# A change to a kernel

A Trainium2 kernel in Tile for eight cores. Each change is traced through the code before it is run; then its result is given, and at the end why.

## The inputs

From the reference program:

~~~python
D_MODEL = 1024
BATCH = 1
SEQ = 512
DEPTH = 1
N_BRANCH = 3
POOL_WINDOWS = (2, 4, 8, 16)
POOL_WIDTH = D_MODEL // 2
POOL_GROUP = POOL_WIDTH // len(POOL_WINDOWS)
CONV_WIDTH = D_MODEL // 2
CONV_K = 3
HEAD_DIM = 64
ATTN_GROUPS = ((128, 1), (512, 4), (2048, 16))
HEADS_PER_GROUP = 4
N_HEADS = HEADS_PER_GROUP * len(ATTN_GROUPS)
ATTN_WIDTH = N_HEADS * HEAD_DIM
ATTN_OUT = HEADS_PER_GROUP * HEAD_DIM
ATTN_BLOCK = 128
D_FF = 4 * D_MODEL
EPS = 1e-6
MASK_VALUE = -1e30
OFF_POOL = 0
OFF_CONV_B = OFF_POOL + POOL_WIDTH
OFF_CONV_C = OFF_CONV_B + CONV_WIDTH
OFF_CONV_X = OFF_CONV_C + CONV_WIDTH
OFF_Q = OFF_CONV_X + CONV_WIDTH
OFF_K = OFF_Q + ATTN_WIDTH
OFF_V = OFF_K + ATTN_WIDTH
OFF_GATE = OFF_V + ATTN_WIDTH
IN_COLS = OFF_GATE + N_BRANCH * D_MODEL
kernel_name = "hybrid_pool_conv_dilated_attn_block"
_drawn_inputs = setup_float32
def setup_float32(seed: int = 0) -> dict:
    key = jax.random.key(0)
    ks = jax.random.split(key, 17)
    L, D = DEPTH, D_MODEL
    def nrm(k, shape, fan_in):
        return jax.random.normal(k, shape, jnp.float32) * (fan_in ** -0.5)
    def gain(k, shape):
        return 1.0 + 0.02 * jax.random.normal(k, shape, jnp.float32)
    return {
        "x": jax.random.normal(ks[0], (BATCH, SEQ, D), jnp.float32),
        "norm_mix": gain(ks[1], (L, D)),
        "w_in": nrm(ks[2], (L, D, IN_COLS), D),
        "b_gate": 0.01 * jax.random.normal(ks[3], (L, N_BRANCH * D), jnp.float32),
        "pool_mix": nrm(ks[4], (L, len(POOL_WINDOWS), POOL_GROUP, POOL_GROUP), POOL_GROUP),
        "pool_scale": gain(ks[5], (L, POOL_WIDTH)),
        "conv_w": nrm(ks[6], (L, CONV_K, CONV_WIDTH), CONV_K),
        "q_gain": gain(ks[7], (L, HEAD_DIM)),
        "k_gain": gain(ks[8], (L, HEAD_DIM)),
        "w_pool_up": nrm(ks[9], (L, POOL_WIDTH, D), POOL_WIDTH),
        "w_conv_out": nrm(ks[10], (L, CONV_WIDTH, D), CONV_WIDTH),
        "w_attn_up": nrm(ks[11], (L, ATTN_OUT, D), ATTN_OUT),
        "w_o": nrm(ks[12], (L, D, D), D),
        "norm_mlp": gain(ks[13], (L, D)),
        "w_ff1": nrm(ks[14], (L, D, D_FF), D),
        "w_ff2": nrm(ks[15], (L, D_FF, D), D_FF),
    }
def setup_float32(seed=0):
    import zlib
    import numpy as np
    out = dict(_drawn_inputs(seed))
    spreads = {}
    factors = {'norm_mix': 2.752,
     'b_gate': 21.853,
     'pool_scale': 28.255,
     'q_gain': 30.061,
     'k_gain': 30.652,
     'norm_mlp': 12.317}
    for name, (base, spread) in spreads.items():
        noise = np.random.default_rng([zlib.crc32(name.encode()), seed]).standard_normal(out[name].shape)
        drawn = base * np.exp(spread * noise) if base else spread * noise
        out[name] = __import__('jax').numpy.asarray(drawn.astype(out[name].dtype))
    for name, factor in factors.items():
        out[name] = (out[name] * factor).astype(out[name].dtype)
    return out
def setup_inputs():
    return {k: jnp.asarray(v).astype(jnp.bfloat16) for k, v in setup_float32(0).items()}
~~~

## The kernel

This version passes the check below.

~~~python
import ml_dtypes
import numpy as np
import concourse.bass as bass
from concourse import mybir
BF = mybir.dt.bfloat16
F32 = mybir.dt.float32
F16 = mybir.dt.float16
ALU = mybir.AluOpType
AF = mybir.ActivationFunctionType
AX = mybir.AxisListType
ET = mybir.EngineType
GROUPS = [list(range(8))]
ALL = ("core_a", "core_b", "hbm")
NEG = -1e30
EPS = 1e-6
def input_shard_spec():
    return {
        "conv_w": (None, None, ALL),
        "w_pool_up": (None, None, ALL),
        "w_conv_out": (None, None, ALL),
        "w_attn_up": (None, None, ALL),
        "w_o": (None, None, ALL),
        "w_ff1": (None, None, ALL),
        "w_ff2": (None, None, ALL),
    }
def _constants():
    bf = ml_dtypes.bfloat16
    ident = np.eye(128, dtype=np.float32)
    l = np.arange(128)
    dl = l[:, None] - l[None, :]
    def m0(drho):
        rel = 4 * dl + drho
        return np.where((rel >= 0) & (rel <= 128), 0.0, NEG)
    m1 = np.where(dl >= 0, 0.0, NEG)
    m2 = np.where((dl >= 0) & (dl % 4 == 0), 0.0, NEG)
    msk = np.zeros((2, 128, 2, 6, 128))
    for p in range(2):
        for r in range(2):
            for k in range(2):
                msk[p, :, r, k] = m0(r - k)
                msk[p, :, r, 2 + k] = m0(2 * p - 2 * (1 - p) + r - k)
            msk[p, :, r, 4] = m1
            msk[p, :, r, 5] = m2
    band = np.zeros((4, 128, 288), np.float32)
    for g in range(4):
        w = 2 ** (g + 1)
        s = np.arange(128)[:, None]
        t = np.arange(144)[None, :]
        inw = (t - s >= 0) & (t - s < w)
        first = inw / np.minimum(t + 1, w)
        rest = inw / w
        d = (t == s) * 1.0
        band[g, :, :144] = first - d
        band[g, :, 144:] = rest - d
    return ident.astype(bf), msk.reshape(2, 128, 1536).astype(bf), band.astype(bf)
def kernel(tc, ins, outs):
    nc = tc.nc
    out = outs[0]
    c_id, c_msk, c_band = (nc.inline_tensor(a, name=f"const{i}") for i, a in enumerate(_constants()))
    with (
        tc.sbuf_pool(name="w", bufs=1) as wp,
        tc.sbuf_pool(name="work", bufs=2) as sp,
        tc.psum_pool(name="mm", bufs=4) as pm,
        tc.psum_pool(name="tp", bufs=2) as pt,
        tc.psum_pool(name="sc", bufs=1) as ps,
    ):
        manual = tc.manual_schedule(engines={ET.PE, ET.Activation, ET.DVE, ET.Pool, ET.SP})
        manual.__enter__()
        ident = wp.tile([128, 128], BF, name="ident")
        nc.scalar.dma_start(out=ident[:], in_=c_id[:, :])
        vnm = wp.tile([8, 128], BF, name="vnm")
        nc.gpsimd.dma_start(out=vnm[:], in_=ins["norm_mix"][0].rearrange("(a p) -> a p", p=128))
        warm = wp.tile([128, 512], BF, name="warm")
        nc.vector.memset(warm[:], 0.0)
        epst = wp.tile([128, 1], F32, name="epst")
        nc.vector.memset(epst[:], EPS)
        scr = wp.tile([128, 1], F32, name="scr")
        nc.scalar.activation(scr[:], epst[:], AF.Sqrt)
        xr = ins["x"][0].rearrange("(l rho) d -> rho l d", rho=4)
        x_t = {}
        for r in range(2):
            for p in range(2):
                x_t[r, p] = wp.tile([128, 1024], BF, name=f"x{r}{p}")
                nc.sync.dma_start(out=x_t[r, p][:], in_=xr[2 * p + r])
        pid = nc.sync.partition_id()
        wiq = ins["w_in"][0].rearrange("(a p) n -> p a n", p=128)
        j = pid // 2
        par = pid % 2
        wq = wp.tile([128, 8, 9, 64], BF, name="wq")
        wcb = wp.tile([128, 8, 2, 64], BF, name="wcb")
        wxp = wp.tile([128, 8, 2, 64], BF, name="wxp")
        def head(base, g, slot):
            off = base + g * 256 + j * 64
            nc.sync.dma_start(out=wq[:, :, slot, :], in_=wiq[:, :, bass.ds(off, 64)])
        for base, g, slot in (
            (2816, 0, 0), (2816, 1, 1), (2816, 2, 2), (2048, 0, 3), (2048, 1, 4), (2048, 2, 5),
        ):
            head(base, g, slot)
        msk = wp.tile([128, 2, 768], BF, name="msk")
        nc.sync.dma_start(out=msk[:], in_=c_msk[bass.ds(par, 1)].rearrange("o p (r f) -> (o p) r f", r=2))
        nc.sync.dma_start(out=wxp[:, :, 0, :], in_=wiq[:, :, bass.ds(1536 + pid * 64, 64)])
        nc.sync.dma_start(out=wxp[:, :, 1, :], in_=wiq[:, :, bass.ds(pid * 64, 64)])
        nc.sync.dma_start(out=wcb[:, :, 0, :], in_=wiq[:, :, bass.ds(1024 + pid * 64, 64)])
        nc.sync.dma_start(out=wcb[:, :, 1, :], in_=wiq[:, :, bass.ds(512 + pid * 64, 64)])
        for base, g, slot in ((3584, 0, 6), (3584, 1, 7), (3584, 2, 8)):
            head(base, g, slot)
        band = wp.tile([128, 288], BF, name="band")
        nc.sync.dma_start(out=band[:], in_=c_band[bass.ds(j, 1)].rearrange("o p f -> (o p) f"))
        wg = wp.tile([128, 3, 8, 128], BF, name="wg")
        for e in range(3):
            nc.sync.dma_start(out=wg[:, e], in_=wiq[:, :, bass.ds(4352 + e * 1024 + pid * 128, 128)])
        mix = wp.tile([128, 4, 128], BF, name="mix")
        nc.sync.dma_start(out=mix[:], in_=ins["pool_mix"][0].rearrange("g c d -> c g d"))
        pup = wp.tile([128, 4, 128], BF, name="pup")
        nc.sync.dma_start(out=pup[:], in_=ins["w_pool_up"][0].rearrange("(g p) n -> p g n", p=128))
        wpc = wp.tile([128, 8, 128], BF, name="wpc")
        nc.sync.dma_start(out=wpc[64:128], in_=ins["w_conv_out"][0].rearrange("(a p) n -> p a n", p=64))
        wat = wp.tile([128, 4, 128], BF, name="wat")
        for h in range(2):
            nc.sync.dma_start(out=wat[64 * h : 64 * h + 64], in_=ins["w_attn_up"][0].rearrange("(a p) n -> p a n", p=64))
        wo = wp.tile([128, 8, 128], BF, name="wo")
        nc.sync.dma_start(out=wo[:], in_=ins["w_o"][0].rearrange("(a p) n -> p a n", p=128))
        vec = wp.tile([32, 128], BF, name="vec")
        nc.gpsimd.memset(vec[:], 0.0)
        pid_g = nc.gpsimd.partition_id()
        for h in range(2):
            nc.gpsimd.dma_start(out=vec[26:27, 64 * h : 64 * h + 64], in_=ins["q_gain"][:, :])
            nc.gpsimd.dma_start(out=vec[27:28, 64 * h : 64 * h + 64], in_=ins["k_gain"][:, :])
        nc.gpsimd.dma_start(out=vec[16:20, :], in_=ins["pool_scale"][0].rearrange("(a p) -> a p", p=128))
        nc.gpsimd.dma_start(out=vec[23:26, 0:64], in_=ins["conv_w"][0])
        nmlp = ins["norm_mlp"][0].rearrange("(a p) -> a p", p=128)
        nc.gpsimd.dma_start(out=vec[8:9, :], in_=nmlp[bass.ds(pid_g, 1), :])
        bg = ins["b_gate"][0].rearrange("(e n) -> e n", e=3)
        nc.gpsimd.dma_start(out=vec[20:23, :], in_=bg[:, bass.ds(pid_g * 128, 128)])
        pid_v = nc.vector.partition_id()
        par_v = pid_v % 2
        pid_a = nc.scalar.partition_id()
        par_a = pid_a % 2
        ones = wp.tile([128, 1], BF, name="ones")
        nc.vector.memset(ones[:], 1.0)
        ident2 = wp.tile([128, 128], BF, name="ident2")
        nc.vector.tensor_scalar(ident2[:], ident[:], 2.0, None, ALU.mult)
        idh = wp.tile([128, 128], F16, name="idh")
        nc.vector.tensor_copy(idh[:], ident[:])
        ue = wp.tile([64, 6, 128], BF, name="ue")
        nc.vector.memset(ue[:, 0:2, 0:1], 0.0)
        w1 = [wp.tile([128, 8, 256], BF, name=f"w1{h}") for h in range(2)]
        w1s = ins["w_ff1"][0].rearrange("(a p) n -> p a n", p=128)
        nc.sync.dma_start(out=w1[0][:], in_=w1s[:, :, 0:256])
        w2 = [wp.tile([128, 8, 2, 128], BF, name=f"w2{h}") for h in range(2)]
        w2s = ins["w_ff2"][0].rearrange("(r h p a) n -> h p r (a n)", r=8, h=2, a=2)
        def late(dst, src, mark):
            nc.gpsimd.memset(mark, 0.0)
            nc.sync.dma_start(out=dst, in_=src)
        pcs = wp.tile([128, 2, 2, 128], BF, name="pcs")
        pca = [wp.tile([128, 8, 256], BF, name=f"pca{r}") for r in range(2)]
        ys = [wp.tile([128, 128], BF, name=f"ys{r}") for r in range(2)]
        ya = [wp.tile([128, 8, 128], BF, name=f"ya{r}") for r in range(2)]
        ms = [wp.tile([128, 256], BF, name=f"ms{r}") for r in range(2)]
        ma = [wp.tile([128, 8, 256], BF, name=f"ma{r}") for r in range(2)]
        x1s = [wp.tile([128, 256], BF, name=f"x1s{r}") for r in range(2)]
        x1g = [wp.tile([128, 256], BF, name=f"x1g{r}") for r in range(2)]
        x1a = [wp.tile([128, 8, 256], BF, name=f"x1a{r}") for r in range(2)]
        sss = [wp.tile([128, 2], F32, name=f"sss{r}") for r in range(2)]
        ssa = [wp.tile([128, 8, 2], F32, name=f"ssa{r}") for r in range(2)]
        hid = [[wp.tile([128, 256], BF, name=f"hid{r}{m}") for m in range(4)] for r in range(2)]
        hida = [[wp.tile([128, 8, 256], BF, name=f"hida{r}{m}") for m in range(4)] for r in range(2)]
        fin = [wp.tile([128, 128], BF, name=f"fin{t}") for t in range(4)]
        fo = [wp.tile([128, 8, 128], BF, name=f"fo{t}") for t in range(4)]
        x1t = [wp.tile([128, 2, 128], BF, name=f"x1t{r}") for r in range(2)]
        shared = [*pca, *ya, *ma, *x1a, *ssa, *sum(hida, []), *fo]
        with tc.collective(replica_groups=GROUPS, shared_outs=[t[:] for t in shared], sems=27) as cc:
            sems = iter(cc.sems)
            def send(dst, src, **kw):
                s = next(sems)
                n = cc.remote_dma_broadcast_einops(dst, src, remote_sem=s, **kw)
                cc.wait_inc(s, n, acquire=[dst])
            AG = dict(repeat="R p f -> S p R f")
            mm = nc.tensor.matmul
            wps0 = pm.tile([128, 512], F32, name="wps0", tag="mm")
            def keep_warm(n, cols=256):
                for i in range(n):
                    mm(wps0[:, 0:cols], lhsT=warm[:, 0:128], rhs=warm[:, 0:cols], start=True, stop=True, skip_group_check=True)
            keep_warm(6, 512)
            vnp = pt.tile([128, 8], BF, name="vnp", tag="tp")
            nc.tensor.transpose(vnp[:], vnm[:], ident[0:8, 0:8])
            gmix = wp.tile([128, 8], F32, name="gmix")
            nc.vector.tensor_copy(gmix[:], vnp[:])
            hT = [wp.tile([128, 8, 2, 128], BF, name=f"hT{r}") for r in range(2)]
            ss4 = wp.tile([128, 2, 2], F32, name="ss4")
            for r in range(2):
                for p in range(2):
                    x = x_t[r, p]
                    sq = sp.tile([128, 1024], BF, name="sq")
                    nc.scalar.activation(sq[:], x[:], AF.Square, accum_out=ss4[:, p, r : r + 1])
            for r in range(2):
                for p in range(2):
                    x = x_t[r, p]
                    n = 8 if r == 0 else 6
                    tp = pt.tile([128, 8, 128], BF, name="tp", tag="tp")
                    tpb = tp if n == 8 else pm.tile([128, 8, 128], BF, name="tpb", tag="mm")
                    for k in range(8):
                        nc.tensor.transpose((tp if k < n else tpb)[:, k, :], x[:, 128 * k : 128 * k + 128], ident[:])
                    if r + p:
                        keep_warm(2)
                    slot = bass.ds(par_v if p == 0 else 1 - par_v, 1)
                    nc.vector.tensor_tensor(
                        hT[r][:, 0:n, slot, :].rearrange("p k o f -> p k (o f)"), tp[:, 0:n], gmix[:, 0:n].unsqueeze(2).to_broadcast([128, n, 128]), ALU.mult
                    )
                    slot = bass.ds(par_a if p == 0 else 1 - par_a, 1)
                    for k in range(n, 8):
                        nc.scalar.activation(hT[r][:, k, slot, :].rearrange("p o f -> p (o f)"), tpb[:, k], AF.Copy, scale=gmix[:, k : k + 1])
            pid_t = nc.tensor.partition_id()
            ms4 = wp.tile([128, 4], F32, name="ms4")
            nc.vector.tensor_scalar(ms4[:], ss4[:].rearrange("p a b -> p (a b)"), 1.0 / 1024, EPS, ALU.mult, ALU.add)
            rt4 = wp.tile([128, 4], F32, name="rt4")
            ebo = wp.tile([128, 4], F32, name="ebo")
            rxo = wp.tile([128, 4], F32, name="rxo")
            rx4 = wp.tile([128, 4], F32, name="rx4")
            rxh = wp.tile([128, 4], F16, name="rxh")
            for q in range(2):
                off = (par_v if q == 0 else 1 - par_v) * 2
                nc.vector.tensor_scalar(ebo[:, 2 * q : 2 * q + 2], ms4[:, bass.ds(off, 2)], EPS, None, ALU.mult)
            def own(r, k, q):
                return hT[r][:, k, q, :]
            v0 = wp.tile([128, 2, 2, 2, 64], BF, name="v0")
            v12 = wp.tile([128, 2, 2, 2, 64], BF, name="v12")
            ss_t, rn_t = {}, {}
            def rms_sum(key, src, n):
                sq = sp.tile([128, n, 64], F32, name=f"qsq{n}")
                nc.scalar.activation(sq[:], src, AF.Square)
                ss = ss_t[key] = wp.tile([128, n], F32, name=f"ss{key}")
                nc.vector.tensor_reduce(ss[:], sq[:], AX.X, ALU.add)
            def rms_root(key, bias):
                ss = ss_t[key]
                for lo, hi, b in bias:
                    nc.scalar.activation(ss[:, lo:hi], ss[:, lo:hi], AF.Sqrt, bias=ebo[:, b : b + 1], scale=1.0 / 64)
            def rms_scale(key, dst, src, n):
                rn = wp.tile([128, n], F32, name=f"rn{key}")
                nc.vector.reciprocal(rn[:], ss_t[key][:])
                nc.vector.tensor_tensor(dst, src, rn[:].unsqueeze(2).to_broadcast([128, n, 64]), ALU.mult)
            nk = [wp.tile([128, 3, 64], BF, name=f"nk{r}") for r in range(2)]
            nq = [wp.tile([128, 3, 64], BF, name=f"nq{r}") for r in range(2)]
            no = wp.tile([128, 2, 64], BF, name="no")
            kall = wp.tile([128, 6, 128], BF, name="kall")
            qall = [wp.tile([128, 2, 128], BF, name=f"qall{r}") for r in range(2)]
            rxb = wp.tile([128, 512], F32, name="rxb")
            qk = []
            for r in range(2):
                t = pm.tile([128, 3, 64], F32, name="qk", tag="mm")
                for k in range(8):
                    mm(t[:], lhsT=own(r, k, 0), rhs=wq[:, k, 0:3, :], start=k == 0, stop=k == 7)
                qk.append(t)
            rms_sum("k0", qk[0][:], 3)
            rms_root("k0", [(0, 3, 0)])
            rms_sum("k1", qk[1][:], 3)
            rms_scale("k0", nk[0][:], qk[0][:], 3)
            nc.scalar.activation(rt4[:], ms4[:], AF.Sqrt)
            qo = pm.tile([128, 2, 64], F32, name="qo", tag="mm")
            for r in range(2):
                for k in range(8):
                    mm(qo[:, r], lhsT=own(r, k, 1), rhs=wq[:, k, 0, :], start=k == 0 and r == 0, stop=k == 7, skip_group_check=True)
            rms_root("k1", [(0, 3, 1)])
            rms_sum("o", qo[:], 2)
            rms_scale("k1", nk[1][:], qk[1][:], 3)
            nc.vector.reciprocal(rx4[:], rt4[:])
            for q in range(2):
                off = (par_v if q == 0 else 1 - par_v) * 2
                nc.vector.tensor_copy(rxo[:, 2 * q : 2 * q + 2], rx4[:, bass.ds(off, 2)])
            nc.vector.tensor_scalar(rxh[:], rxo[:], 64.0, None, ALU.mult)
            qq = []
            qq2 = ps.tile([128, 1024], F32, name="s")
            for r in range(2):
                t = qq2[:, 512 * r : 512 * r + 192].rearrange("p (a b) -> p a b", b=64)
                for k in range(8):
                    mm(t, lhsT=own(r, k, 0), rhs=wq[:, k, 3:6, :], start=k == 0, stop=k == 7)
                qq.append(t)
            rms_root("o", [(0, 1, 2), (1, 2, 3)])
            rms_sum("q0", qq[0], 3)
            rms_scale("o", no[:], qo[:], 2)
            vps = pt.tile([128, 32], BF, name="vps", tag="tp")
            nc.tensor.transpose(vps[:], vec[:], ident[0:32, 0:32])
            vt = wp.tile([128, 32], F32, name="vt")
            nc.vector.tensor_copy(vt[:], vps[:])
            rms_root("q0", [(0, 3, 0)])
            rms_sum("q1", qq[1], 3)
            gain = wp.tile([128, 1], F32, name="gain")
            nc.vector.scalar_tensor_tensor(gain[:], vt[:, 26:27], 0.125, vt[:, 27:28], ALU.mult, ALU.mult)
            rms_scale("q0", nq[0][:], qq[0], 3)
            rms_root("q1", [(0, 3, 1)])
            def zmm(t, w, rs, ks):
                for k in ks:
                    for i, r in enumerate(rs):
                        mm(
                            t[:, 256 * i : 256 * i + 256], lhsT=w(k), rhs=hT[r][:, k].rearrange("p a b -> p (a b)"),
                            start=k == 0 and i == 0, stop=k == 7 and i == len(rs) - 1, skip_group_check=True,
                        )
            def nat(ap):
                return ap.rearrange("c (l p r) -> c r p l", p=2, r=2)
            def tok(ap):
                return ap.rearrange("c (r p l) -> c r p l", p=2, r=2)
            def flat(ap):
                return ap.rearrange("p a b -> p (a b)")
            wx = lambda k: flat(wxp[:, k])
            wc = lambda k: flat(wcb[:, k])
            def turnq(r):
                tq = pt.tile([128, 2, 128], BF, name="tq", tag="tp")
                nc.tensor.transpose(tq[:, 0], flat(nq[r][:, 0:2]), ident[:])
                nc.tensor.transpose(tq[:, 1], flat(nq[r][:, 1:3]), ident[:])
                nc.scalar.copy(qall[r][:, 0], tq[:, 0])
                nc.scalar.copy(qall[r][64:128, 1], tq[64:128, 1])
            pr, den, pT = {}, {}, {}
            def scores(r):
                s = ps.tile([128, 1024], F32, name="s")
                mm(s[:, 0:512], lhsT=qall[r][0:64, 0, :], rhs=flat(kall[0:64, 0:4]), start=True, stop=True, skip_group_check=True)
                mm(s[:, 512:640], lhsT=qall[r][64:128, 0, :], rhs=kall[64:128, r, :], start=True, stop=False, skip_group_check=True)
                mm(s[:, 640:768], lhsT=qall[r][64:128, 1, :], rhs=kall[64:128, 4 + r, :], start=False, stop=True, skip_group_check=True)
                nm = sp.tile([128, 1], F32, name="nm")
                sn = sp.tile([128, 768], F32, name="sn")
                nc.vector.tensor_tensor_reduce(
                    out=sn[:], in0=s[:, 0:768], in1=msk[:, r], scale=-1.0, scalar=3e38, op0=ALU.add, op1=ALU.min, accum_out=nm[:]
                )
                pr[r] = sp.tile([128, 768], BF, name="pr")
                den[r] = sp.tile([128, 1], F32, name="den")
                nc.scalar.activation(pr[r][:], sn[:], AF.Exp, bias=nm[:], scale=-1.0, accum_out=den[r][:])
            pn = {}
            def scale(r):
                rd = sp.tile([128, 1], F32, name="rd")
                nc.vector.reciprocal(rd[:], den[r][:])
                pn[r] = sp.tile([128, 768], BF, name="pn")
                nc.vector.tensor_scalar(pn[r][:], pr[r][:], rd[:], None, ALU.mult)
            def turn(r):
                tpp = pt.tile([128, 6, 128], BF, name="tpp", tag="tp")
                for i in range(6):
                    nc.tensor.transpose(tpp[:, i, :], pn[r][:, 128 * i : 128 * i + 128], ident[:])
                pT[r] = sp.tile([128, 6, 128], BF, name="pT")
                nc.scalar.copy(pT[r][:], tpp[:])
            def weigh(r):
                yp = pm.tile([128, 128], F32, name="yp", tag="mm")
                vs = [v0[:, 0, 0], v0[:, 0, 1], v0[:, 1, 0], v0[:, 1, 1], v12[:, r, 0], v12[:, r, 1]]
                for i in range(6):
                    mm(yp[:], lhsT=flat(vs[i]), rhs=pT[r][:, i, :], start=i == 0, stop=i == 5)
                nc.scalar.copy(ys[r][:], yp[:])
                send(ya[r][:], ys[r][:], **AG)
            tk = pt.tile([128, 6, 128], BF, name="tk", tag="tp")
            for r in range(2):
                nc.tensor.transpose(tk[:, r], nk[r][:, 0:2].rearrange("p a b -> p (a b)"), ident[:])
                nc.tensor.transpose(tk[:, 4 + r], nk[r][:, 1:3].rearrange("p a b -> p (a b)"), ident[:])
            rxp = pm.tile([128, 512], F32, name="rxp", tag="mm")
            for r in range(2):
                for p in range(2):
                    c = 256 * r + 128 * p
                    mm(rxp[:, c : c + 128], lhsT=rxh[:, 2 * p + r : 2 * p + r + 1].to_broadcast([128, 128]), rhs=idh[:],
                       start=r + p == 0, stop=r + p == 2, skip_group_check=True)
            nc.scalar.activation(rxb[:], rxp[:], AF.Copy, scale=1.0 / 64)
            for r in range(2):
                nc.tensor.transpose(tk[0:64, 2 + r], no[:, r], ident[:])
            nc.vector.tensor_scalar(kall[:, 0:2], tk[:, 0:2], gain[:], None, ALU.mult)
            nc.vector.tensor_scalar(kall[0:64, 2:4], tk[0:64, 2:4], gain[0:64], None, ALU.mult)
            nc.vector.tensor_scalar(kall[64:128, 4:6], tk[64:128, 4:6], gain[64:128], None, ALU.mult)
            rms_scale("q1", nq[1][:], qq[1], 3)
            zxp = pm.tile([128, 512], F32, name="z", tag="mm")
            zmm(zxp, wx, (0, 1), range(0, 3))
            turnq(0)
            nc.scalar.activation(scr[:], epst[:], AF.Exp)
            zmm(zxp, wx, (0, 1), range(3, 5))
            scores(0)
            zmm(zxp, wx, (0, 1), range(5, 7))
            turnq(1)
            zmm(zxp, wx, (0, 1), range(7, 8))
            vp = (par_v, 1 - par_v)
            up = wp.tile([64, 512], BF, name="up")
            for q in range(2):
                nc.vector.tensor_tensor(
                    nat(up[:])[:, :, bass.ds(vp[q], 1)].rearrange("c r o l -> c r (o l)"), tok(zxp[64:128])[:, :, q], tok(rxb[64:128])[:, :, q], ALU.mult
                )
            scale(0)
            xs = wp.tile([64, 512], BF, name="xs")
            nc.vector.tensor_tensor(xs[:], zxp[0:64], rxb[0:64], ALU.mult)
            zcb = pm.tile([128, 512], F32, name="z", tag="mm")
            zmm(zcb, wc, (0, 1), range(0, 5))
            scores(1)
            turn(0)
            zmm(zcb, wc, (0, 1), range(5, 8))
            cbn = wp.tile([128, 512], BF, name="cbn")
            nc.vector.tensor_tensor(cbn[:], zcb[:], rxb[:], ALU.mult)
            for q in range(2):
                nc.vector.tensor_tensor(ue[:, bass.ds(vp[q] * 2 + 2, 2)], tok(cbn[0:64])[:, :, q], tok(xs[:])[:, :, q], ALU.mult)
            nc.vector.tensor_copy(ue[:, 0:2, 1:128], ue[:, 4:6, 0:127])
            tu = pt.tile([128, 4, 64], BF, name="tu", tag="tp")
            for i in range(4):
                nc.tensor.transpose(tu[:, i, :], up[:, 128 * i : 128 * i + 128], ident[0:64, 0:64])
            ut = wp.tile([128, 4, 64], BF, name="ut")
            nc.scalar.copy(ut[:], tu[:])
            for r in range(2):
                b = pm.tile([128, 3, 64], F32, name="qv", tag="mm")
                for k in range(8):
                    mm(b[:], lhsT=own(r, k, 0), rhs=wq[:, k, 6:9, :], start=k == 0, stop=k == 7)
                nc.scalar.activation(v12[:, r], b[:, 1:3].unsqueeze(2).to_broadcast([128, 2, 2, 64]), AF.Copy, scale=rxo[:, r : r + 1])
                nc.scalar.activation(v0[:, 0, r], b[:, 0].unsqueeze(1).to_broadcast([128, 2, 64]), AF.Copy, scale=rxo[:, r : r + 1])
            o = pm.tile([128, 2, 64], F32, name="qvo", tag="mm")
            for r in range(2):
                for k in range(8):
                    mm(o[:, r], lhsT=own(r, k, 1), rhs=wq[:, k, 6, :], start=k == 0 and r == 0, stop=k == 7 and r == 1, skip_group_check=True)
            for r in range(2):
                nc.scalar.activation(v0[:, 1, r], o[:, r].unsqueeze(1).to_broadcast([128, 2, 64]), AF.Copy, scale=rxo[:, 2 + r : 3 + r])
            cv = wp.tile([64, 3, 4, 128], BF, name="cv")
            for i in range(3):
                nc.vector.tensor_scalar(cv[:, i], ue[:, i : i + 4], vt[0:64, 23 + i : 24 + i], None, ALU.mult)
            pd = pm.tile([64, 512], F32, name="pd", tag="mm")
            for i in range(4):
                n = 144 if i < 3 else 128
                bo = 0 if i == 0 else 144
                mm(
                    pd[:, 128 * i : 128 * i + n], lhsT=ut[:, i, :], rhs=band[:, bo : bo + n],
                    start=i == 0, stop=i == 3, skip_group_check=True,
                )
            for r in range(2):
                nc.scalar.copy(pcs[0:64, r], nat(pd[:])[:, r])
            nc.vector.tensor_tensor(cv[:, 1], cv[:, 1], cv[:, 0], ALU.add)
            nc.vector.tensor_tensor(cv[:, 2], cv[:, 2], cv[:, 1], ALU.add)
            for q in range(2):
                nc.vector.tensor_tensor(
                    pcs[64:128, :, bass.ds(vp[q], 1)].rearrange("c r o l -> c r (o l)"), cv[:, 2, bass.ds(vp[q] * 2, 2)], tok(cbn[64:128])[:, :, q], ALU.mult
                )
            pus = wp.tile([128, 4, 128], BF, name="pus")
            nc.gpsimd.tensor_tensor(pus[:], pup[:], vt[:, 16:20].unsqueeze(2).to_broadcast([128, 4, 128]), ALU.mult)
            for r in range(2):
                send(pca[r][:], pcs[:, r].rearrange("c p l -> c (p l)"), **AG)
            weigh(0)
            late(w1[1][:], w1s[:, :, 256:512], w1[1][0:1, 0, 0:1])
            late(w2[0][:].rearrange("p r a n -> p r (a n)"), w2s[0], w2[0][0:1, 0, 0, 0:1])
            bgh = wp.tile([128, 3], F32, name="bgh")
            nc.vector.tensor_scalar(bgh[:], vt[:, 20:23], 0.5, None, ALU.mult)
            ghalf = wp.tile([128, 1], F32, name="ghalf")
            nc.vector.tensor_scalar(ghalf[:], vt[:, 8:9], 0.5, None, ALU.mult)
            tg = {}
            def gate(r, e):
                z = pm.tile([128, 256], F32, name="zg", tag="mm")
                zmm(z, lambda k: wg[:, e, k], (r,), range(8))
                zn = sp.tile([128, 256], F32, name="zn")
                for q in range(2):
                    nc.vector.tensor_tensor(
                        zn[:, bass.ds(vp[q] * 128, 128)], z[:, 128 * q : 128 * q + 128], rxb[:, 256 * r + 128 * q : 256 * r + 128 * q + 128], ALU.mult
                    )
                tg[r, e] = sp.tile([128, 256], BF, name=f"tg{e}")
                nc.scalar.activation(tg[r, e][:], zn[:], AF.Tanh, bias=bgh[:, e : e + 1], scale=0.5)
            gate(0, 0)
            tm = pt.tile([128, 4, 128], BF, name="tm", tag="tp")
            for g in range(4):
                nc.tensor.transpose(tm[:, g, :], mix[:, g, :], ident[:])
            mT = wp.tile([128, 4, 128], BF, name="mT")
            nc.scalar.copy(mT[:], tm[:])
            scale(1)
            gate(0, 1)
            for h in range(2):
                wps = pm.tile([64, 4, 128], F32, name="wps", tag="mm")
                for i in range(4):
                    R = 4 * h + i
                    mm(
                        wps[:, i, :], lhsT=mT[:, R // 2, 64 * (R % 2) : 64 * (R % 2) + 64], rhs=pus[:, R // 2, :], start=i == 0, stop=i == 3, skip_group_check=True
                    )
                nc.scalar.copy(wpc[0:64, 4 * h : 4 * h + 4], wps[:])
            gate(0, 2)
            def branches(r):
                za = [pm.tile([128, 128], F32, name="za", tag="mm") for p in range(2)]
                for i in range(4):
                    for p in range(2):
                        mm(za[p][:], lhsT=wat[64 * p : 64 * p + 64, i, :], rhs=ya[r][64 * p : 64 * p + 64, 2 * i + p, :], start=i == 0, stop=i == 3)
                mat = []
                for p in range(2):
                    mat.append(sp.tile([128, 128], BF, name=f"mat{p}"))
                    nc.vector.scalar_tensor_tensor(mat[p][:], tg[r, 2][:, 128 * p : 128 * p + 128], 1.0, za[p][:], ALU.add, ALU.mult)
                for p in range(2):
                    c = slice(128 * p, 128 * p + 128)
                    zp = pm.tile([128, 128], F32, name="zp", tag="mm")
                    zc = pm.tile([128, 128], F32, name="zc", tag="mm")
                    for R in range(8):
                        mm(zp[:], lhsT=wpc[0:64, R, :], rhs=pca[r][0:64, R, c], start=R == 0, stop=R == 7)
                        mm(zc[:], lhsT=wpc[64:128, R, :], rhs=pca[r][64:128, R, c], start=R == 0, stop=R == 7)
                    mp = sp.tile([128, 128], BF, name="mp")
                    mc = sp.tile([128, 128], BF, name="mc")
                    mpa = sp.tile([128, 128], BF, name="mpa")
                    nc.vector.scalar_tensor_tensor(mp[:], tg[r, 0][:, c], 1.0, zp[:], ALU.add, ALU.mult)
                    nc.vector.scalar_tensor_tensor(mc[:], tg[r, 1][:, c], 1.0, zc[:], ALU.add, ALU.mult)
                    nc.vector.tensor_tensor(mpa[:], mp[:], mat[p][:], ALU.add)
                    nc.vector.tensor_tensor(ms[r][:, c], mc[:], mpa[:], ALU.add)
                    send(ma[r][:, :, c], ms[r][:, c], **AG)
            zo_t = {}
            def residual(r):
                zs = ps.tile([128, 1024], F32, name="s")
                zo_t[r] = [zs[:, 512 * p : 512 * p + 128] for p in range(2)]
                for p in range(2):
                    mm(zo_t[r][p], lhsT=x_t[r, p][:, bass.ds(pid_t * 128, 128)], rhs=ident2[:], start=True, stop=False, skip_group_check=True)
            def outproj(r):
                for p in range(2):
                    c = slice(128 * p, 128 * p + 128)
                    zo = zo_t[r][p]
                    for R in range(8):
                        mm(zo, lhsT=wo[:, R, :], rhs=ma[r][:, R, c], start=False, stop=R == 7, skip_group_check=True)
                    nc.scalar.activation(x1g[r][:, c], zo, AF.Copy, scale=ghalf[:])
                    send(x1a[r][:, :, c], x1g[r][:, c], **AG)
                    nc.vector.tensor_scalar(x1s[r][:, c], zo, 0.5, None, ALU.mult)
            sqx = wp.tile([128, 512], BF, name="sqx")
            def squares(r):
                nc.vector.tensor_tensor(sqx[:, 256 * r : 256 * r + 256], x1s[r][:], x1s[r][:], ALU.mult)
            def owncols(r):
                tx = pt.tile([128, 2, 128], BF, name="tx", tag="tp")
                for p in range(2):
                    nc.tensor.transpose(tx[:, p, :], x1s[r][:, 128 * p : 128 * p + 128], ident[:])
                nc.scalar.copy(x1t[r][:], tx[:])
            branches(0)
            turn(1)
            gate(1, 0)
            weigh(1)
            late(w2[1][:].rearrange("p r a n -> p r (a n)"), w2s[1], w2[1][0:1, 0, 0, 0:1])
            gate(1, 1)
            gate(1, 2)
            residual(0)
            outproj(0)
            branches(1)
            squares(0)
            residual(1)
            owncols(0)
            r2 = wp.tile([128, 4], F32, name="r2")
            def ff1(r, m):
                f = pm.tile([128, 256], F32, name="f", tag="mm")
                for R in range(8):
                    mm(f[:], lhsT=w1[m // 2][:, R, m % 2 :: 2], rhs=x1a[r][:, R, :], start=R == 0, stop=R == 7)
                rl = sp.tile([128, 256], BF, name="rl")
                nc.scalar.activation(rl[:], f[:], AF.Relu)
                nc.vector.tensor_tensor(hid[r][m][:], rl[:], rl[:], ALU.mult)
            def spread(r, m):
                send(hida[r][m][:], hid[r][m][:], **AG)
            def rowsums(r):
                pss = pt.tile([128, 2], F32, name="pss", tag="tp")
                for p in range(2):
                    c = 256 * r + 128 * p
                    mm(pss[:, p : p + 1], lhsT=sqx[:, c : c + 128], rhs=ones[:], start=p == 0, stop=p == 1, skip_group_check=True)
                nc.vector.tensor_copy(sss[r][:], pss[:])
                send(ssa[r][:], sss[r][:], **AG)
            def rowscale(r):
                ssr = wp.tile([128, 2], F32, name=f"ssr{r}")
                nc.vector.tensor_reduce(ssr[:], ssa[r][:].rearrange("p a b -> p b a"), AX.X, ALU.add)
                nc.vector.tensor_scalar(ssr[:], ssr[:], 1.0 / 1024, EPS, ALU.mult, ALU.add)
                nc.vector.reciprocal(r2[:, 2 * r : 2 * r + 2], ssr[:])
            def ff2(t, n=1):
                r, p = t // 2, t % 2
                w = 128 // n
                for h in range(n):
                    c = slice(w * h, w * h + w)
                    f2 = pm.tile([128, w], F32, name="f2", tag="mm")
                    for m in range(4):
                        for R in range(8):
                            mm(f2[:], lhsT=hida[r][m][:, R, 128 * p : 128 * p + 128], rhs=w2[m // 2][:, R, m % 2, c], start=m + R == 0, stop=m + R == 10)
                    nc.vector.scalar_tensor_tensor(fin[t][:, c], f2[:], r2[:, t : t + 1], x1t[r][:, p, c], ALU.mult, ALU.add)
                    send(fo[t][:, :, c], fin[t][:, c], **AG)
            def store(t, eng=nc.sync):
                r, p = t // 2, t % 2
                orow = out[0].rearrange("(l rho) d -> rho l d", rho=4)[2 * p + r]
                eng.dma_start(out=orow, in_=fo[t][:].rearrange("p a b -> p (a b)"))
            ff1(0, 0)
            spread(0, 0)
            rowsums(0)
            ff1(0, 1)
            ff1(0, 2)
            outproj(1)
            spread(0, 1)
            squares(1)
            spread(0, 2)
            ff1(0, 3)
            spread(0, 3)
            rowscale(0)
            owncols(1)
            rowsums(1)
            for m in range(4):
                ff1(1, m)
                spread(1, m)
            rowscale(1)
            ff2(0)
            ff2(1)
            store(0)
            ff2(2)
            store(1)
            ff2(3, 2)
            store(2, nc.gpsimd)
            store(3)
        manual.__exit__(None, None, None)
~~~

## The check

Each version is built for the chip and then run in the instruction-level simulator with its race detector on. The run must end, and the outputs must be finite and agree with the reference within bounds. A version can fail by a data race, a semaphore race, a deadlock, NaN or inf, wrong values, a read of memory that it has not written, or a refusal by the build. The simulator fills memory that was never written with NaN and refuses most reads of bytes that still belong to an earlier tile. Tile gives a tile its slot at its first write; tiles of one tag take their slots in the order in which the code first writes them, while other ready work may be reordered; a deadlock over slots is found when the kernel is built.

## Change 1, to the kernel above

~~~diff
--- before.py
+++ after.py
@@ -407,6 +407,11 @@
             cv = wp.tile([64, 3, 4, 128], BF, name="cv")
             for i in range(3):
                 nc.vector.tensor_scalar(cv[:, i], ue[:, i : i + 4], vt[0:64, 23 + i : 24 + i], None, ALU.mult)
+            tm = pt.tile([128, 4, 128], BF, name="tm", tag="tp")
+            for g in range(4):
+                nc.tensor.transpose(tm[:, g, :], mix[:, g, :], ident[:])
+            mT = wp.tile([128, 4, 128], BF, name="mT")
+            nc.scalar.copy(mT[:], tm[:])
             pd = pm.tile([64, 512], F32, name="pd", tag="mm")
             for i in range(4):
                 n = 144 if i < 3 else 128
@@ -425,11 +430,6 @@
                 )
             pus = wp.tile([128, 4, 128], BF, name="pus")
             nc.gpsimd.tensor_tensor(pus[:], pup[:], vt[:, 16:20].unsqueeze(2).to_broadcast([128, 4, 128]), ALU.mult)
-            for r in range(2):
-                send(pca[r][:], pcs[:, r].rearrange("c p l -> c (p l)"), **AG)
-            weigh(0)
-            late(w1[1][:], w1s[:, :, 256:512], w1[1][0:1, 0, 0:1])
-            late(w2[0][:].rearrange("p r a n -> p r (a n)"), w2s[0], w2[0][0:1, 0, 0, 0:1])
             bgh = wp.tile([128, 3], F32, name="bgh")
             nc.vector.tensor_scalar(bgh[:], vt[:, 20:23], 0.5, None, ALU.mult)
             ghalf = wp.tile([128, 1], F32, name="ghalf")
@@ -445,14 +445,16 @@
                     )
                 tg[r, e] = sp.tile([128, 256], BF, name=f"tg{e}")
                 nc.scalar.activation(tg[r, e][:], zn[:], AF.Tanh, bias=bgh[:, e : e + 1], scale=0.5)
+            def spread_pc(r):
+                send(pca[r][:], pcs[:, r].rearrange("c p l -> c (p l)"), **AG)
+            spread_pc(0)
+            gate(0, 2)
+            scale(1)
+            weigh(0)
+            spread_pc(1)
+            late(w1[1][:], w1s[:, :, 256:512], w1[1][0:1, 0, 0:1])
+            late(w2[0][:].rearrange("p r a n -> p r (a n)"), w2s[0], w2[0][0:1, 0, 0, 0:1])
             gate(0, 0)
-            tm = pt.tile([128, 4, 128], BF, name="tm", tag="tp")
-            for g in range(4):
-                nc.tensor.transpose(tm[:, g, :], mix[:, g, :], ident[:])
-            mT = wp.tile([128, 4, 128], BF, name="mT")
-            nc.scalar.copy(mT[:], tm[:])
-            scale(1)
-            gate(0, 1)
             for h in range(2):
                 wps = pm.tile([64, 4, 128], F32, name="wps", tag="mm")
                 for i in range(4):
@@ -461,7 +463,7 @@
                         wps[:, i, :], lhsT=mT[:, R // 2, 64 * (R % 2) : 64 * (R % 2) + 64], rhs=pus[:, R // 2, :], start=i == 0, stop=i == 3, skip_group_check=True
                     )
                 nc.scalar.copy(wpc[0:64, 4 * h : 4 * h + 4], wps[:])
-            gate(0, 2)
+            gate(0, 1)
             def branches(r):
                 za = [pm.tile([128, 128], F32, name="za", tag="mm") for p in range(2)]
                 for i in range(4):
@@ -482,14 +484,13 @@
                     mc = sp.tile([128, 128], BF, name="mc")
                     mpa = sp.tile([128, 128], BF, name="mpa")
                     nc.vector.scalar_tensor_tensor(mp[:], tg[r, 0][:, c], 1.0, zp[:], ALU.add, ALU.mult)
+                    nc.vector.tensor_tensor(mpa[:], mp[:], mat[p][:], ALU.add)
                     nc.vector.scalar_tensor_tensor(mc[:], tg[r, 1][:, c], 1.0, zc[:], ALU.add, ALU.mult)
-                    nc.vector.tensor_tensor(mpa[:], mp[:], mat[p][:], ALU.add)
                     nc.vector.tensor_tensor(ms[r][:, c], mc[:], mpa[:], ALU.add)
                     send(ma[r][:, :, c], ms[r][:, c], **AG)
             zo_t = {}
             def residual(r):
-                zs = ps.tile([128, 1024], F32, name="s")
-                zo_t[r] = [zs[:, 512 * p : 512 * p + 128] for p in range(2)]
+                zo_t[r] = [pt.tile([128, 128], F32, name="zo", tag="tp")[:] for p in range(2)]
                 for p in range(2):
                     mm(zo_t[r][p], lhsT=x_t[r, p][:, bass.ds(pid_t * 128, 128)], rhs=ident2[:], start=True, stop=False, skip_group_check=True)
             def outproj(r):
@@ -511,11 +512,11 @@
                 nc.scalar.copy(x1t[r][:], tx[:])
             branches(0)
             turn(1)
-            gate(1, 0)
+            gate(1, 2)
             weigh(1)
             late(w2[1][:].rearrange("p r a n -> p r (a n)"), w2s[1], w2[1][0:1, 0, 0, 0:1])
+            gate(1, 0)
             gate(1, 1)
-            gate(1, 2)
             residual(0)
             outproj(0)
             branches(1)
~~~

### Trace

1. The hunks, in order.
 - Transposes of `mix` into `tm` (pool `pt`, tag "tp") and the copy to `mT` move up, before `pd`.
 - The two `pca` sends, `weigh(0)` and the two `late` calls leave their place before `bgh`.
 - After `gate` is defined: `spread_pc(0)`, `gate(0, 2)`, `scale(1)`, `weigh(0)`, `spread_pc(1)`, the `late` calls, `gate(0, 0)`.
 - `gate(0, 1)` now follows the `wps` loop.
 - In `branches`, `mpa` is computed before `mc`.
 - `residual` drops the `ps` tile `zs` and takes two [128, 128] F32 tiles from `pt`, tag "tp", two slots.
 - `gate(1, 2)` goes before `weigh(1)`, with `gate(1, 0)` and `gate(1, 1)` after it.

2. `tm` moved. Is `mix` loaded and the slot free? `mix` is written by a sync DMA near the top, and Tile makes the wait. Its predecessors on "tp" are `tpp` of `turn(0)` and `tu`, read by `nc.scalar.copy(pT[r][:], tpp[:])` and `nc.scalar.copy(ut[:], tu[:])`, both earlier in ACT order. `tm` takes the slot of `tpp`. `mT` is written before the `wps` loop reads it. Closed.

3. Sends. Could the semaphore order break? `next(sems)` is drawn in code order and is the same on every core. Count: pca 2, ya 2, ma 4, x1a 4, hida 8, ssa 2, fo 3 + 2 = 5. The sum is 27, equal to `sems=27`. Each is used once. `pcs` is complete before `spread_pc(0)`, since the `pd` copies and the conv products precede it. Closed.

4. `weigh(0)` after `scale(1)`. It reads `pT[0]`, written by `turn(0)`; tag "pT" has two slots and `pT[1]` comes only in `turn(1)`, after `branches(0)`. `scale(1)` reads `den[1]` and `pr[1]` from `scores(1)`, earlier, and `pn[1]` takes the second slot. `v0` and `v12` are written before. The `late` marks touch `w1[1]` and `w2[0]`, first read in `ff1` and `ff2`. Closed.

5. Gates. Tags `tg0..tg2` have two slots each. `gate(0, 0..2)` all precede `branches(0)`; `gate(1, 0..2)` all precede `branches(1)`. `bgh` is written before the first gate. The `mpa`/`mc` swap keeps operands: `mp` and `mat[p]` exist before `mpa`, and `mc` before `ms`. Closed.

6. `residual`: is the space legal? A tile of 128 × 4 = 512 B fits one padded bank; "tp" is already 2 KiB wide (8 × 128 × 2 B). Banks are 4 for "mm", 2 for "tp", 2 for "s", 8 in all, as the Trainium skill's page "PSUM — Partial Sum Buffer" gives. Each `zo` has its own bank, so `start=True` of one does not clear the other's bits.

7. First trip. `residual(0)`: does it find slots? The previous "tp" tile is `tpp` of `turn(1)`, read by ACT. Both slots go to `zo(0,0)` and `zo(0,1)`. `outproj(0)` follows at once with no "tp" tile between: it accumulates, then reads through ACT into `x1g` and DVE into `x1s`. Both slots are released after that.

8. Second trip. The unchanged order is `branches(1)`, `squares(0)`, `residual(1)`, `owncols(0)`, then `ff1(0, 0)`, `spread(0, 0)`, `rowsums(0)`, `ff1(0, 1)`, `ff1(0, 2)`, `outproj(1)`. `residual(1)` writes `zo(1,0)` and `zo(1,1)`: both "tp" slots are taken again. Their last accessors are the `mm(zo, ..., start=False, ...)` and the two reads inside `outproj(1)`.

9. `owncols(0)` then does `tx = pt.tile([128, 2, 128], BF, name="tx", tag="tp")` and its first write is a PE transpose. Which slot can it take? The third tile in a two-slot tag needs `zo(1,0)` released, and that needs `outproj(1)`. `rowsums(0)` needs another for `pss`, also before `outproj(1)`.

10. Can `outproj(1)` run ahead of `tx`? The schedule is `tc.manual_schedule(engines={ET.PE, ...})`, with PE, ACT and DVE named, so their instructions stand in the written order. The `outproj(1)` matmuls are behind the `tx` transposes on PE. The transposes wait for the slot; the slot waits for those matmuls and the reads after them. The cycle closes and does not depend on data or timing. Before the change `zo` sat in the "s" tile, so this edge did not exist.

11. Weighing: the reordered gates, sends and transposes close. The slot cycle between `zo(1, ·)` and `tx` is certain on the written order and met while slots are given out at build, before any value exists. The forecast is a deadlock over tag "tp", found by the build.

Verdict before the run: it deadlocks (chance of passing: 3 in 100).

### Result

The version deadlocked.

~~~text
concourse.bass_interp.DeadlockException: Deadlock detected!
Tile tx_934 (needed by I-935, InstMatmult from kernel.py::511) is waiting for a slot of tag 'tp' of pool 'tp' (bufs=2); all of that tag's slots are held by zo_930, zo_931.
If the tiles on a line above must be live at the same time, raise bufs= for their tag or give some of them another tag.
Core 0, ins I-936, InstMatmult from kernel.py::511 deadlocked waiting for instruction I-935, InstMatmult from kernel.py::511 to start in instruction I-936
Core 0, ins I-937, InstTensorCopy from kernel.py::512 deadlocked waiting for instruction I-936, InstMatmult from kernel.py::511 to complete in instruction I-937
Core 0, ins I-937, InstTensorCopy from kernel.py::512 deadlocked waiting for instruction I-935, InstMatmult from kernel.py::511 to complete in instruction I-937
Core 0, ins I-940, InstMatmult from kernel.py::530 deadlocked waiting for instruction I-936, InstMatmult from kernel.py::511 to start in instruction I-940
Core 0, ins I-941, InstMatmult from kernel.py::530 deadlocked waiting for instruction I-940, InstMatmult from kernel.py::530 to start in instruction I-941
Core 0, ins I-942, InstMatmult from kernel.py::530 deadlocked waiting for instruction I-941, InstMatmult from kernel.py::530 to start in instruction I-942
Core 0, ins I-946, InstMatmult from kernel.py::530 deadlocked waiting for instruction I-945, InstMatmult from concourse/kernel
~~~

## Trying a fix

Steps 8 to 10 found this fault: `zo_930` and `zo_931` are the tiles of `residual(1)`, and `tx_934` is that of `owncols(0)`. The repair must take both `zo` slots only after `tx` and `pss`, directly before `outproj(1)`, as `residual(0)` already does.

~~~diff
--- before.py
+++ after.py
@@ -522,5 +522,4 @@
             branches(1)
             squares(0)
-            residual(1)
             owncols(0)
             r2 = wp.tile([128, 4], F32, name="r2")
@@ -566,4 +565,5 @@
             ff1(0, 1)
             ff1(0, 2)
+            residual(1)
             outproj(1)
             spread(0, 1)
~~~

`tx` and `pss` of the first half now take the slots that `outproj(0)` freed. `residual(1)` waits only for their ACT and DVE copies, which stand earlier, and `outproj(1)` frees both slots before `owncols(1)`. Pool space and the 27 sends stay unchanged, and `x_t` and `ident2` persist. The remaining risk is a fault in the moved gates or sends that the deadlock hid; their orders appear free of cycles. Chance of passing: 93 in 100.

The patched version passed the check.

The run confirms that the build no longer meets the deadlock and that the moved gates, sends and transposes pass together; none was tested alone, and the patched version was not run on a chip. The patch cures the fault for the check. It gives up the early place of the `residual(1)` matmuls, ahead of `owncols(0)` and the first `ff1` calls. The place directly before `outproj(1)` is not required, as the proposal's "must" has it: by the slot rule, any place after `rowsums(0)` and before `outproj(1)` leaves `tx` and `pss` their slots. Returning `zo` to the `ps` tile should also break the cycle, but undoes that hunk.

## Why change 1 failed

The deciding rule is Tile's: a tile holds its slot from its first write until all its accessors have finished, and the next tile of a full tag waits for that. `rowsums(0)` would have met the same wall with `pss`. In the kernel before the change, `zs` came from `ps`, a separate pool, so `tx` and `pss` did not compete with it.

On a chip. The build stops while the instructions are being ordered, so no program exists and nothing reaches a chip.

The trace in hindsight. The forecast of a deadlock over tag "tp" was right. Steps 9 and 10 decided it, and both hold. The 27 sends and the eight banks (4 + 2 + 2) recount correctly. Step 10 takes from `tc.manual_schedule(engines={ET.PE, ...})` that PE keeps the written order; its definition is not printed, and the message's chain of PE instructions waiting to start agrees. The patched version keeps the moved gates, sends and `mix` transposes and passes, which agrees with steps 2 to 5, though no hunk was run alone.

To carry over. When an accumulator tile is moved to a tag with other users, list every tile of that tag whose span from first write to last access overlaps the accumulator's, on each call of the helper, and count those that the written order makes live at once, the accumulator's own tiles included, against `bufs`.
